# A change to a kernel

A Trainium2 kernel in Tile for eight cores. Each change is traced through the code before it is run; then its result is given, and at the end why.

## The inputs

From the reference program:

~~~python
D_MODEL = 1024
BATCH = 1
SEQ = 512
DEPTH = 2
D_MIX = 1024
MLA_HEADS = 8
QK_NOPE = 64
QK_ROPE = 32
QK_HEAD = QK_NOPE + QK_ROPE
V_HEAD = 64
Q_LORA = 384
KV_LORA = 256
MLA_WIDTH = MLA_HEADS * V_HEAD
ROPE_THETA = 10000.0
Q_BLOCK = 128
POOL_WINDOWS = (2, 4, 8, 16)
POOL_GROUPS = len(POOL_WINDOWS)
POOL_WIDTH = D_MIX - MLA_WIDTH
POOL_GROUP_DIM = POOL_WIDTH // POOL_GROUPS
D_IN = Q_LORA + KV_LORA + QK_ROPE + POOL_WIDTH
D_FF = 2816
EPS = 1e-6
kernel_name = "hybrid_mla_pool_macaron_encoder"
_drawn_inputs = setup_float32
def setup_float32(seed: int = 0) -> dict:
    key = jax.random.key(0)
    ks = jax.random.split(key, 20)
    f32 = jnp.float32
    def w(k, shape, fan_in):
        return jax.random.normal(k, shape, f32) * (fan_in ** -0.5)
    def gain(k, shape):
        return 1.0 + 0.02 * jax.random.normal(k, shape, f32)
    return {
        "x": jax.random.normal(ks[0], (BATCH, SEQ, D_MODEL), f32),
        "ffn1_norm": gain(ks[1], (DEPTH, D_MODEL)),
        "ffn1_w_gu": w(ks[2], (DEPTH, D_MODEL, 2 * D_FF), D_MODEL),
        "ffn1_w_down": w(ks[3], (DEPTH, D_FF, D_MODEL), D_FF),
        "mix_norm": gain(ks[4], (DEPTH, D_MODEL)),
        "w_in": w(ks[5], (DEPTH, D_MODEL, D_IN), D_MODEL),
        "q_lat_norm": gain(ks[6], (DEPTH, Q_LORA)),
        "kv_lat_norm": gain(ks[7], (DEPTH, KV_LORA)),
        "w_uq": w(ks[8], (DEPTH, Q_LORA, MLA_HEADS * QK_HEAD), Q_LORA),
        "w_uk": w(ks[9], (DEPTH, KV_LORA, MLA_HEADS * QK_NOPE), KV_LORA),
        "w_uv": w(ks[10], (DEPTH, KV_LORA, MLA_HEADS * V_HEAD), KV_LORA),
        "q_norm": gain(ks[11], (DEPTH, QK_HEAD)),
        "k_norm": gain(ks[12], (DEPTH, QK_HEAD)),
        "w_pool": w(ks[13], (DEPTH, POOL_GROUPS, POOL_GROUP_DIM, POOL_GROUP_DIM), POOL_GROUP_DIM),
        "pool_scale": gain(ks[14], (DEPTH, POOL_WIDTH)),
        "w_out": w(ks[15], (DEPTH, D_MIX, D_MODEL), D_MIX),
        "ffn2_norm": gain(ks[16], (DEPTH, D_MODEL)),
        "ffn2_w_gu": w(ks[17], (DEPTH, D_MODEL, 2 * D_FF), D_MODEL),
        "ffn2_w_down": w(ks[18], (DEPTH, D_FF, D_MODEL), D_FF),
    }
def setup_float32(seed=0):
    import zlib
    import numpy as np
    out = dict(_drawn_inputs(seed))
    spreads = {}
    factors = {'ffn1_norm': 4.879,
     'mix_norm': 3.926,
     'q_lat_norm': 8.0,
     'kv_lat_norm': 8.0,
     'q_norm': 8.0,
     'k_norm': 8.0,
     'pool_scale': 4.023,
     'ffn2_norm': 6.246}
    for name, (base, spread) in spreads.items():
        noise = np.random.default_rng([zlib.crc32(name.encode()), seed]).standard_normal(out[name].shape)
        drawn = base * np.exp(spread * noise) if base else spread * noise
        out[name] = __import__('jax').numpy.asarray(drawn.astype(out[name].dtype))
    for name, factor in factors.items():
        out[name] = (out[name] * factor).astype(out[name].dtype)
    return out
def setup_inputs():
    return {k: jnp.asarray(v).astype(jnp.bfloat16) for k, v in setup_float32(0).items()}
~~~

## The kernel

This version passes the check below. Parts that the changes do not touch are left out, as marked.

~~~python
import numpy as np
import ml_dtypes
import concourse.bass as bass
from concourse import mybir
ALL = ("core_a", "core_b", "hbm")
BF = mybir.dt.bfloat16
F32 = mybir.dt.float32
F16 = mybir.dt.float16
I32 = mybir.dt.int32
ACT = mybir.ActivationFunctionType
ALU = mybir.AluOpType
AX = mybir.AxisListType
GROUPS = [list(range(8))]
EPS = 1e-6
HID = 352
LAT = {"P": 0.2, "V": 0.13, "S": 0.2, "G": 0.1}
def input_shard_spec():
    return {
        "ffn1_w_down": (None, ALL, None),
        "ffn2_w_down": (None, ALL, None),
        "w_uq": (None, None, ALL),
        "w_uk": (None, None, ALL),
        "w_uv": (None, None, ALL),
        "w_pool": (None, ("core_a", "core_b"), None, "hbm"),
        "pool_scale": (None, ALL),
    }
def _rope_table():
    pos = np.arange(512, dtype=np.float32)
    inv = (10000.0 ** (-np.arange(0, 32, 2, dtype=np.float32) / 32)).astype(np.float32)
    ang = pos[:, None] * inv[None, :]
    c, s = np.cos(ang), np.sin(ang)
    tab = np.concatenate([c, c, -s, s], axis=1).astype(np.float32)
    return np.ascontiguousarray(tab.reshape(4, 128, 64).transpose(1, 0, 2))
def _band_table():
    out = np.zeros((8, 128, 5, 128), np.float32)
    for core in range(8):
# ... lines 37 to 39 left out
        for i in range(512):
            lo, hi = max(i - left, 0), min(i + right + 1, 512)
            full[lo:hi, i] = 1.0 / (hi - lo)
            full[i, i] -= 1.0
        blk = lambda a, b: full[a * 128 : a * 128 + 128, b * 128 : b * 128 + 128]
# ... lines 45 to 47 left out
    def __init__(self):
        self.t = None
class Sched:
    def __init__(self):
        self.free = {"P": 0.0, "V": 0.0, "S": 0.0, "G": 0.0}
        self.threads = []
        self.n = 0
    def spawn(self, gen, t, prio=0):
        ev = Ev()
        self.n += 1
        self._next({"gen": gen, "prio": prio, "n": self.n, "ev": ev}, t, None)
        return ev
    def _next(self, th, t, eng):
        self.now = t + LAT.get(eng, 0.0)
        try:
            th["req"] = th["gen"].send(eng)
        except StopIteration:
            th["ev"].t = self.now
            return
        if isinstance(th["req"], tuple):
            th["req"], th["sp"] = {th["req"][0]: th["req"][1]}, th["req"][2] if len(th["req"]) > 2 else 0
        else:
            th["sp"] = 0
        same = eng == "P" and isinstance(th["req"], dict) and "P" in th["req"]
        th["t"] = t if same else self.now
        self.threads.append(th)
    def run(self):
        while self.threads:
            best = None
            for th in self.threads:
                r = th["req"]
                if isinstance(r, Ev):
                    if r.t is None:
                        continue
                    key = (max(th["t"], r.t), -1, 0, th["n"])
                    eng = None
                elif isinstance(r, float):
                    key, eng = (th["t"] + r, -1, 0, th["n"]), None
                else:
                    eng = min(r, key=lambda e: max(th["t"], self.free[e]) + r[e])
                    key = (max(th["t"], self.free[eng]), th["sp"], th["prio"], th["n"])
                if best is None or key < best[0]:
                    best = (key, th, eng)
            key, th, eng = best
            self.threads.remove(th)
            if eng is None:
                self._next(th, key[0], None)
            else:
                end = key[0] + th["req"][eng]
                self.free[eng] = end
                self._next(th, end, eng)
def kernel(tc, ins, outs):
    nc = tc.nc
    v, s, pe, sp = nc.vector, nc.scalar, nc.tensor, nc.sync
    out = outs[0]
    ident_d = nc.inline_tensor(np.eye(128).astype(ml_dtypes.bfloat16), name="ident_tab")
    rope_d = nc.inline_tensor(_rope_table(), name="rope_tab")
    band_d = nc.inline_tensor(_band_table(), name="band_tab")
    sc = Sched()
    with (
        tc.sbuf_pool(name="const", bufs=1) as cp,
        tc.sbuf_pool(name="wts", bufs=1) as wp,
        tc.sbuf_pool(name="act", bufs=2) as ap,
        tc.sbuf_pool(name="st", bufs=2) as stp,
        tc.psum_pool(name="ps", bufs=1) as pp,
    ):
        def bank(tag, dtype=F32, shape=None):
            return pp.tile(shape or [128, 512], dtype, tag=tag, bufs=1, name="bk" + tag)
        ident = cp.tile([128, 128], BF, name="ident")
        s.dma_start(out=ident[:], in_=ident_d[:, :])
        xrow = [ap.tile([128, 1024], BF, tag=f"fin{j}", bufs=1, name=f"xrow{j}") for j in range(4)]
        sp.dma_start(out=xrow[0][:], in_=ins["x"][0, 0:128, :])
        gsrc = cp.tile([48, 128], BF, name="gsrc")
        for n, key in enumerate(("ffn1_norm", "mix_norm", "ffn2_norm")):
# ... lines 122 to 125 left out
        x0 = cp.tile([128, 4, 128], BF, name="x0")
        id16 = cp.tile([128, 128], F16, name="id16")
        id8 = cp.tile([128, 128], F16, name="id8")
        sel = cp.tile([128, 64], F16, name="sel")
        ones = cp.tile([128, 128], BF, name="ones")
        lones = cp.tile([128, 2], BF, name="lones")
        warm = cp.tile([128, 128], BF, name="warm")
        epsc = cp.tile([128, 2], F32, name="epsc")
        gains = cp.tile([128, 3, 2, 8], F32, name="gains")
        wgu = [wp.tile([128, 8, 2, 384], BF, name=f"wgu{i}") for i in range(3)]
        wdn = [wp.tile([128, 3, 1024], BF, name=f"wdn{i}") for i in range(3)]
# ... lines 137 to 151 left out
        def dn_dmas(f):
            l, key = f // 2, ("ffn1", "ffn2")[f % 2]
            dsrc = ins[key + "_w_down"][l]
            return [
                lambda t=t, k=k: sp.dma_start(out=wdn[f % 3][0:k, t, :], in_=dsrc[t * 128 : t * 128 + k, :])
                for t, k in ((0, 128), (1, 128), (2, 96))
            ]
        rope = cp.tile([128, 4, 64], F32, name="rope")
        band = cp.tile([128, 5, 128], BF, name="band")
        mixw = [{}, {}]
        def mix_dmas(l):
            m, o = mixw[l], []
            def tile(key, shape):
                m[key] = wp.tile(shape, BF, name=f"{key}_{l}")
                return m[key]
            def dma(dst, src, at=None):
                o.append((dst[0:1] if at is None else at, lambda: sp.dma_start(out=dst, in_=src)))
            wic = ins["w_in"][l].rearrange("(c p) n -> p c n", p=128)
            wlt = ins["w_in"][l][:, 0:640].rearrange("(c p) (t n) -> p c t n", p=128, n=128)
            ls = tile("ls", [128, 8, 128])
# ... lines 172 to 175 left out
            row = tile("row", [128, 8, 128])
# ... lines 177 to 198 left out
        def gate(*tiles):
            yield ("G", 0.1)
            for t in tiles:
                nc.gpsimd.memset(t, 0.0)
# ... lines 203 to 216 left out
        def loader():
            for t0, dt, groups in load_plan:
                if t0 > sc.now:
                    yield float(t0 - sc.now)
                for grp in groups:
                    if isinstance(grp, Ev):
                        yield grp
                        continue
                    yield from gate(*[g[0] for g in grp])
                    for g in grp:
                        g[1]()
                    yield float(dt)
        def pairs(items, n):
            return [items[i : i + n] for i in range(0, len(items), n)]
        gud = lambda f: [(wgu[f % 3][0:1, cc * 2, h, 0:1], d) for (cc, h), d in zip(
# ... lines 232 to 241 left out
        def prep_mix(l):
            m = mixw[l]
            E = lambda dv, ds: {"V": dv, "S": ds}
            def ev(e, dst, src, scale=None):
                if e == "S":
                    s.activation(dst, src, ACT.Copy, scale=1.0 if scale is None else scale)
                elif scale is None:
                    v.tensor_copy(dst, src)
                else:
                    v.tensor_scalar(dst, src, scale, None, ALU.mult)
            lg = wp.tile([128, 5], F32, name=f"latgf{l}")
            ev((yield E(0.07, 0.2)), lg[:], m["latg"][:])
            m["uq"] = wp.tile([128, 3, 128], F16, name=f"wuq{l}")
            m["ukv"] = wp.tile([128, 2, 128], F16, name=f"wukv{l}")
# ... lines 256 to 261 left out
            m["ps"] = wp.tile([128, 1], F32, name=f"pscale{l}")
            ev((yield E(0.07, 0.2)), m["ps"][64:128, :], m["psb"][64:128, :])
            g = wp.tile([128, 2, 96], F32, name=f"qkg{l}")
            ev((yield E(0.15, 0.2)), g[:, 0, :], m["qkb"][:, 0, :], 1.0 / 16)
            ev((yield E(0.15, 0.2)), g[:, 1, :], m["qkb"][:, 1, :], float(np.sqrt(96.0)))
            tab = wp.tile([128, 4, 256], F32, name=f"qktab{l}")
# ... lines 268 to 278 left out
        def rsqrt(val, n, o):
            y = stp.tile([128, n], I32, tag=f"rs0_{n}", bufs=4, name="rs0")
            yield ("V", 0.08)
            v.tensor_scalar(y[:], val.bitcast(I32), -0.5, float(0x5F1FFFF9), ALU.mult, ALU.add)
            y = y[:].bitcast(F32)
            for it, (k0, k1) in enumerate(((-0.703952253, 0.703952253 * 2.38924456), (-0.5, 1.5))):
                a = stp.tile([128, n], F32, tag=f"rsa_{n}", bufs=4, name="rsa")
                b = stp.tile([128, n], F32, tag=f"rsb_{n}", bufs=4, name="rsb")
                y1 = stp.tile([128, n], F32, tag=f"rsy_{n}_{it}", bufs=4, name="rsy")
                yield ("V", 0.08)
                v.tensor_tensor(a[:], y, y, ALU.mult)
                yield ("V", 0.08)
                v.scalar_tensor_tensor(b[:], a[:], k0, val, ALU.mult, ALU.mult)
                yield ("V", 0.08)
                v.scalar_tensor_tensor(y1[:], b[:], k1, y, ALU.add, ALU.mult)
                y = y1[:]
            o[0] = y
# ... lines 296 to 304 left out
        def buffer(kind, j):
            if kind in ("aa", "ao"):
                return ap.tile([128, 8, 128], F16, tag="recv", bufs=8, name="recv")
            if kind in ("xm", "xf"):
                return ap.tile([128, 8, 128], F16, tag="xa", bufs=12, name="xa")
            if kind == "la":
                return ap.tile([128, 5, 128], F16, tag=f"la{j}", bufs=1, name="la")
            return ap.tile([128, 8, 128], BF, tag=f"fin{j}", bufs=1, name="fin")
# ... lines 313 to 325 left out
        def broadcast(key, src, out, **pat):
            yield opened[key]
            yield ("G", 0.1)
            dst = cur["buf"].pop(key)
            sem = cur["sem"][key]
            inc = cur["cc"].remote_dma_broadcast_einops(dst[:], src, remote_sem=sem, **pat)
            cur["cc"].wait_inc(sem, inc, acquire=[dst[:]])
            out.append(dst)
            if not cur["buf"]:
                cur["cm"].__exit__(None, None, None)
                open_block()
        def copy(e, dst, src, **kw):
            if e == "S":
                s.activation(dst, src, ACT.Copy, **kw)
            else:
                v.tensor_copy(dst, src)
        xT, xa = {}, {}
        def norm_gather(j, kind, l):
            x = xT[j]
            sq = ap.tile([128, 8, 16], BF, tag=f"sq{j}", bufs=1, name="sq")
            yield ("S", 0.2)
            s.activation(sq[:], x[:], ACT.Square)
            xg = ap.tile([128, 8, 16], F32, tag=f"xg{j}", bufs=1, name="xg")
            g = gains[:, kind, l, :].unsqueeze(2).to_broadcast([128, 8, 16])
            def gained():
                yield gready
                yield ("V", 0.2)
                v.tensor_tensor(xg[:], x[:], g, ALU.mult)
            sc.spawn(gained(), sc.now - 0.15, -1)
            ps = bank(f"a{j}", F32, [128, 16])
            yield ("P", 0.25, -2)
            for c in range(8):
                pe.matmul(ps[:], lhsT=ones[:], rhs=sq[:, c, :], start=(c == 0), stop=(c == 7))
            val = stp.tile([128, 16], F32, tag="val", bufs=4, name="val")
            yield ("V", 0.08)
            v.tensor_scalar(val[:], ps[:], 1.0 / 1024, EPS, ALU.mult, ALU.add)
            o = [None]
            yield from rsqrt(val[:], 16, o)
            xn = ap.tile([128, 8, 16], F16, tag=f"xn{j}", bufs=2, name="xn")
            yield ("V", 0.2)
            v.tensor_tensor(xn[:], xg[:], o[0].unsqueeze(1).to_broadcast([128, 8, 16]), ALU.mult)
            o = []
            key = (("xm", l) if kind == 1 else ("xf", 2 * l + kind // 2), j)
            yield from broadcast(key, xn[:].rearrange("p c r -> p (c r)"), o, repeat="R p f -> S p R f")
            dst = o[0]
            xa[j] = lambda c: dst[:, :, c * 16 : c * 16 + 16]
            yield 1.7
        def first_norm(j):
            xr = xrow[j]
            junk = ap.tile([128, 1024], BF, tag=f"part{j}", bufs=1, name="xjunk")
            ss = stp.tile([128, 1], F32, tag="xss", bufs=4, name="xss")
            yield ("S", 1.0)
            s.activation(junk[:], xr[:], ACT.Square, accum_out=ss[:])
            val = stp.tile([128, 1], F32, tag="xval", bufs=4, name="xval")
            yield ("V", 0.08)
            v.tensor_scalar(val[:], ss[:], 1.0 / 1024, EPS, ALU.mult, ALU.add)
            o = [None]
            yield from rsqrt(val[:], 1, o)
            xs = ap.tile([128, 8, 128], F16, tag="recv", bufs=8, name="xs")
            yield ("V", 0.35)
            v.tensor_scalar(xs[:].rearrange("p c d -> p (c d)"), xr[:], o[0], None, ALU.mult)
            pt = bank(f"a{j}", F16, [128, 8, 128])
            dst = ap.tile([128, 8, 128], F16, tag="xa", bufs=12, name="xa")
            g = gains[:, 0, 0, :]
            yield gready
            evs = []
            def ev_v():
                yield ("V", 0.62)
                v.tensor_tensor(
                    dst[:, 0:4, :], pt[:, 0:4, :], g[:, 0:4].unsqueeze(2).to_broadcast([128, 4, 128]), ALU.mult
                )
            def ev_s():
                for c in range(4, 8):
                    yield ("S", 0.2)
                    s.activation(dst[:, c, :], pt[:, c, :], ACT.Copy, scale=g[:, c : c + 1])
            for hf in range(2):
                yield ("P", 0.45)
                for c in range(hf * 4, hf * 4 + 4):
                    pe.transpose(pt[:, c, :], xs[:, c, :], id16[:])
                evs.append(sc.spawn((ev_v, ev_s)[hf](), sc.now))
            for e in evs:
                yield e
            xa[j] = lambda c: dst[:, c, :]
        def load_xT(j):
            pt = bank(f"b{j}", BF, [128, 128])
            yield ("P", 0.1)
            pe.transpose(pt[:], x0[:, j, :], ident[:])
            t = ap.tile([128, 8, 16], F32, tag=f"xT{j}", bufs=2, name="xT")
            yield ("V", 0.2)
            v.tensor_copy(t[:], pt[:].rearrange("p (r c) -> p c r", c=8))
            xT[j] = t
        def evac_reduce(key, j, mm, dur, idm, pr, last=False, on_pe=True):
            part = ap.tile([128, 8, 8, 16], F16, tag=f"part{j}", bufs=1, name="part")
            evs = []
            def evac(ps, hf, eng):
                e = yield (eng or {"S": 0.48, "V": 0.6})
                src = ps[:].rearrange("p c (S r) -> p S c r", r=16)
                copy(e, part[:, :, hf * 4 : hf * 4 + 4, :], src)
            for hf in range(2):
                ps = bank(("a", "b")[hf] + str(j), F32, [128, 4, 128])
                yield ("P", dur * 4, pr)
                for c in range(4):
                    mm(ps[:, c, :], hf * 4 + c)
                evs.append(sc.spawn(evac(ps, hf, None), sc.now))
            yield evs[0]
            yield evs[1]
            o = []
            yield from broadcast((key, j), part[:].rearrange("p S c r -> p S (c r)"), o, rearrange="R p S f -> S p R f")
            recv = o[0]
            arrive = sc.now + 1.6
            if j not in xT:
                yield from load_xT(j)
            yield float(max(0.0, arrive - sc.now))
            if on_pe:
                red = bank(f"a{j}", F32, [128, 128])
                yield ("P", 0.53, -1)
                for r in range(8):
                    pe.matmul(red[:], lhsT=idm[:], rhs=recv[:, r, :], start=(r == 0), stop=(r == 7))
            else:
                red = ap.tile([128, 128], F32, tag=f"red{j}", bufs=1, name="red")
                yield ("V", 1.14)
                v.tensor_reduce(red[:], recv[:].rearrange("p R f -> p f R"), AX.X, ALU.add)
            k = 8.0 if idm is id8 and not on_pe else 1.0
            yield ("V", 0.2)
            rv = red[:].rearrange("p (c r) -> p c r", c=8)
            if last:
                xo = ap.tile([128, 16, 8], BF, tag=f"xo{j}", bufs=1, name="xo")
                v.scalar_tensor_tensor(xo[:].rearrange("p r c -> p c r"), rv, k, xT[j][:], ALU.mult, ALU.add)
                xT[j] = xo
                return
            xn = ap.tile([128, 8, 16], F32, tag=f"xT{j}", bufs=2, name="xT")
            v.scalar_tensor_tensor(xn[:], rv, k, xT[j][:], ALU.mult, ALU.add)
            xT[j] = xn
        def ffn(f, j, last=False):
            pr = 10 + 10 * f
            w, x = wgu[f % 3], xa[j]
            gp, up = bank(f"a{j}", F32, [128, 3, 128]), bank(f"b{j}", F32, [128, 3, 128])
            th = ap.tile([128, 3, 128], F32, tag="th", bufs=3, name="th")
            sg = ap.tile([128, 3, 128], F32, tag="sg", bufs=3, name="sg")
            h = ap.tile([128, 3, 128], F16, tag=f"h{j}", bufs=1, name="h")
            def silu(t0, t1):
                n = t1 - t0
                yield ("S", 0.05 + 0.105 * n)
                s.activation(th[:, t0:t1], gp[:, t0:t1], ACT.Tanh, scale=0.5)
                yield ("V", 0.06 + 0.135 * n)
                v.scalar_tensor_tensor(sg[:, t0:t1], th[:, t0:t1], 1.0, gp[:, t0:t1], ALU.add, ALU.mult)
                yield ("V", 0.06 + 0.135 * n)
                v.scalar_tensor_tensor(h[:, t0:t1], sg[:, t0:t1], 1.0 / 32, up[:, t0:t1], ALU.mult, ALU.mult)
            evs = []
            for t in range(3):
                for hh, ps in ((0, gp), (1, up)):
                    yield ("P", 0.53, pr)
                    for c in range(8):
                        pe.matmul(
                            ps[:, t, :],
                            lhsT=w[:, c, hh, t * 128 : t * 128 + 128],
                            rhs=x(c),
                            start=(c == 0),
                            stop=(c == 7),
                        )
                if t == 1:
                    evs.append(sc.spawn(silu(0, 2), sc.now))
                if t == 2:
                    evs.append(sc.spawn(silu(2, 3), sc.now))
            yield evs[0]
            yield evs[1]
            if f == 0 and j == 3:
                ffn0_done.t = sc.now
            if j == 1 and f % 2 == 0:
                pgo[f // 2].t = sc.now
            def mm(ps, c):
                for t in range(3):
                    k = 128 if t < 2 else 96
                    pe.matmul(
                        ps,
                        lhsT=wdn[f % 3][0:k, t, c * 128 : c * 128 + 128],
                        rhs=h[0:k, t, :],
                        start=(t == 0),
                        stop=(t == 2),
                    )
            yield from evac_reduce(("aa", f), j, mm, 0.2, id8, pr - 5, last)
        pgo = [Ev(), Ev()]
        mx = []
        for l in range(2):
            d = {"front": [Ev() for _ in range(4)], "prow_ev": [Ev() for _ in range(4)]}
            d["prow"] = wp.tile([128, 4, 128], F16, name=f"prow{l}")
            d["qT"] = wp.tile([128, 4, 128], F16, name=f"qT{l}")
            d["kT"] = wp.tile([128, 4, 128], F16, name=f"kT{l}")
            d["vb"] = wp.tile([128, 4, 66], F16, name=f"vb{l}")
            d["qk"] = wp.tile([128, 4, 2, 97], F16, name=f"qk{l}")
            nc.gpsimd.memset(d["kT"][96:97, :, :], -1.0)
            nc.gpsimd.memset(d["vb"][:, :, 64:65], 1.0)
            mx.append(d)
        def front(l, j):
            m, d, x = mixw[l], mx[l], xa[j]
            lsq = ap.tile([128, 5, 128], BF, tag=f"lsq{j}", bufs=1, name="lsq")
            def prow(zt):
                zr = bank(f"b{j}", F32, [128, 128])
                yield ("P", 0.07, 1)
                pe.matmul(zr[:], lhsT=zt, rhs=id16[:], start=True, stop=True)
                yield ("S", 0.16)
                s.activation(d["prow"][:, j, :], zr[:], ACT.Copy)
            def z(ps, w):
                for c in range(8):
                    pe.matmul(ps, lhsT=w[:, c, :], rhs=x(c), start=(c == 0), stop=(c == 7))
            pr = 18 + 20 * l
            zb = bank(f"b{j}", F32, [128, 2, 128])
            yield ("P", 0.53, pr - 3)
            z(zb[:, 0, :], m["ls"])
            lb = ap.tile([128, 2, 128], F16, tag=f"lb{j}", bufs=1, name="lb")
            e = yield {"S": 0.16, "V": 0.2}
            copy(e, lb[:, 0, :], zb[:, 0, :])
            o = []
            yield from broadcast(
                (("la", l), j), lb[0:80, 0, :], o, repeat="R (t j) f -> S (R j) t f", sizes={"t": 5}
            )
            la = o[0]
            arrive = sc.now + 1.7
            yield ("P", 0.53, pr)
            z(zb[:, 1, :], m["row"])
            e = yield {"S": 0.16, "V": 0.2}
            copy(e, lb[:, 1, :], zb[:, 1, :])
            kpe, zt = lb[:, 0, :], lb[:, 1, :]
            ep = sc.spawn(prow(zt), sc.now)
            yield float(max(0.0, arrive - sc.now))
            def squares():
                yield ("V", 0.4)
                v.tensor_tensor(lsq[:], la[:], la[:], ALU.mult)
            sqd = sc.spawn(squares(), sc.now)
            ph = bank(f"a{j}", F32, [128, 322])
            yield ("P", 0.45, 1)
            for t in range(3):
                pe.matmul(ph[:, 0:128], lhsT=la[:, t, :], rhs=m["uq"][:, t, :], start=(t == 0), stop=(t == 2))
            for t in range(2):
                pe.matmul(ph[:, 192:320], lhsT=la[:, 3 + t, :], rhs=m["ukv"][:, t, :], start=(t == 0), stop=(t == 1))
            pe.matmul(ph[:, 128:192], lhsT=kpe, rhs=sel[:], start=True, stop=True)
            ph_done = sc.now
            yield sqd
            yield ("P", 0.1, 1)
            for o, a, n in ((320, 0, 3), (321, 3, 2)):
                for t in range(n):
                    pe.matmul(
                        ph[:, o : o + 1],
                        lhsT=lsq[:, a + t, :],
                        rhs=lones[:, o - 320 : o - 319],
                        start=(t == 0),
                        stop=(t == n - 1),
                    )
            ss = stp.tile([128, 4], F32, tag="ss", bufs=4, name="ss")
            tq = ap.tile([128, 256], F32, tag="tq", bufs=4, name="tq")
            def sumsq(col, lo, hi):
                junk = ap.tile([128, 96], BF, tag="junk", bufs=4, name="junk")
                yield ("S", 0.25)
                s.activation(junk[:, 0 : hi - lo], ph[:, lo:hi], ACT.Square, accum_out=ss[:, col : col + 1])
            def gainrope():
                yield ("V", 0.34)
                v.tensor_tensor(tq[:], ph[:, 0:256], m["tab"][:, j, :], ALU.mult)
                pv = tq[:, 64:192].rearrange("p (a b) -> p a b", a=2)
                yield ("V", 0.1)
                v.tensor_tensor(pv[:, :, 0:32], pv[:, :, 0:32], pv[:, :, 32:64], ALU.add)
            t0 = ph_done
            eq = [sc.spawn(sumsq(*a), t0) for a in ((1, 128, 160), (2, 192, 256), (0, 0, 96))]
            val = stp.tile([128, 3], F32, tag="val3", bufs=4, name="val3")
            tt = stp.tile([128, 4], F32, tag="tt", bufs=4, name="tt")
            yield ("V", 0.08)
            v.tensor_tensor(tt[:, 0:2], ph[:, 320:322], epsc[:], ALU.add)
            yield ("V", 0.08)
            v.tensor_copy(val[:, 1:2], tt[:, 1:2])
            eg = sc.spawn(gainrope(), sc.now)
            for e in eq:
                yield e
            yield ("V", 0.08)
            v.scalar_tensor_tensor(tt[:, 2:3], ss[:, 1:2], tt[:, 1:2], ss[:, 2:3], ALU.mult, ALU.add)
            yield ("V", 0.08)
            v.scalar_tensor_tensor(val[:, 0:1], tt[:, 0:1], EPS, ss[:, 0:1], ALU.mult, ALU.add)
            yield ("V", 0.08)
            v.scalar_tensor_tensor(val[:, 2:3], tt[:, 1:2], 96.0 * EPS, tt[:, 2:3], ALU.mult, ALU.add)
            o = [None]
            yield from rsqrt(val[:], 3, o)
            r = o[0]
            qk = d["qk"]
            yield eg
            def kscale():
                yield ("V", 0.08)
                v.scalar_tensor_tensor(tt[:, 3:4], r[:, 2:3], tt[:, 1:2], r[:, 1:2], ALU.mult, ALU.mult)
                yield ("V", 0.08)
                v.tensor_scalar(qk[:, j, 1, 64:96], tq[:, 128:160], tt[:, 3:4], None, ALU.mult)
            ek = sc.spawn(kscale(), sc.now)
            def vscale():
                yield ("S", 0.2)
                s.activation(d["vb"][:, j, 0:64], ph[:, 256:320], ACT.Copy, scale=r[:, 1:2])
            def qscale():
                yield ("V", 0.1)
                v.tensor_scalar(qk[:, j, 0, 0:96], tq[:, 0:96], r[:, 0:1], None, ALU.mult)
            eqs = sc.spawn(qscale(), sc.now)
            yield ("S", 0.2)
            s.activation(qk[:, j, 1, 0:64], tq[:, 192:256], ACT.Copy, scale=r[:, 2:3])
            evv = sc.spawn(vscale(), sc.now)
            yield ek
            yield eqs
            yield ep
            pt = bank(f"b{j}", F16, [96, 2, 128])
            yield ("P", 0.14, 1)
            pe.transpose(pt[:, 1, :], qk[:, j, 1, 0:96], id16[:])
            pe.transpose(pt[:, 0, :], qk[:, j, 0, 0:96], id16[:])
            yield ("S", 0.16)
            s.activation(d["kT"][0:96, j, :], pt[:, 1, :], ACT.Copy)
            yield ("V", 0.12)
            v.tensor_copy(d["qT"][0:96, j, :], pt[:, 0, :])
            yield evv
        def attend(l, j):
            m, d = mixw[l], mx[l]
            qk, qT, kT, vb, prow = d["qk"], d["qT"], d["kT"], d["vb"], d["prow"]
            ay = ap.tile([128, 128], F16, tag=f"ay{j}", bufs=1, name="ay")
            def pool():
                pm = bank(f"b{j}", F32, [128, 128])
                terms = [(j, 0 if j == 0 else (2 if j == 3 else 1))]
                if j < 3:
                    terms.append((j + 1, 3))
                if j > 0:
                    terms.append((j - 1, 4))
                yield ("P", 0.2, 3)
                for n, (jj, b) in enumerate(terms):
                    pe.matmul(pm[:], lhsT=prow[:, jj, :], rhs=band[:, b, :], start=(n == 0), stop=(n == len(terms) - 1))
                mxd = ap.tile([128, 128], F16, tag="mxd", bufs=4, name="mxd")
                yield ("S", 0.16)
                s.activation(mxd[:], pm[:], ACT.Copy)
                py = bank(f"b{j}", F32, [128, 128])
                yield ("P", 0.07, 3)
                pe.matmul(py[64:128, :], lhsT=m["pool"][:], rhs=mxd[:], start=True, stop=True)
                yield ("S", 0.25)
                s.activation(ay[64:128, :], py[64:128, :], ACT.Copy, scale=m["ps"][64:128, :])
            pd = sc.spawn(pool(), sc.now, 3)
            ps = bank(f"a{j}", F32, [128, 512])
            yield ("P", 0.27, 2)
            pe.matmul(ps[:], lhsT=qT[0:96, j, :], rhs=kT[0:96, :, :], start=True, stop=True)
            yield ("V", 0.6)
            v.tensor_reduce(qk[:, j, 0, 96:97], ps[:], AX.X, ALU.max)
            pt = bank(f"a{j}", F16, [97, 128])
            yield ("P", 0.07, 1)
            pe.transpose(pt[:], qk[:, j, 0, :], id16[:])
            yield ("V", 0.1)
            v.tensor_copy(qT[96:97, j, :], pt[96:97, :])
            yield pd
            st = bank(f"b{j}", F32, [128, 4, 128])
            yield ("P", 0.27, 1)
            for t in range(4):
                pe.matmul(st[:, t, :], lhsT=kT[0:97, t, :], rhs=qT[0:97, j, :], start=True, stop=True)
            pT = ap.tile([128, 4, 128], F16, tag=f"pT{j}", bufs=1, name="pT")
            yield ("S", 0.48)
            s.activation(pT[:], st[:], ACT.Exp, scale=16.0)
            po = bank(f"a{j}", F32, [128, 65])
            yield ("P", 0.15, 1)
            for t in range(4):
                pe.matmul(po[:], lhsT=pT[:, t, :], rhs=vb[:, t, 0:65], start=(t == 0), stop=(t == 3))
            rc = stp.tile([128, 1], F32, tag="rc", bufs=4, name="rc")
            yield ("V", 0.07)
            v.reciprocal(rc[:], po[:, 64:65])
            av = ap.tile([128, 64], F16, tag="av", bufs=4, name="av")
            yield ("V", 0.12)
            v.tensor_scalar(av[:], po[:, 0:64], rc[:], None, ALU.mult)
            pa = bank(f"a{j}", F16, [64, 128])
            yield ("P", 0.07, 1)
            pe.transpose(pa[:], av[:], id16[:])
            yield ("V", 0.12)
            v.tensor_copy(ay[0:64, :], pa[:])
            def mm(dst, c):
                pe.matmul(dst, lhsT=m["out"][:, c * 128 : c * 128 + 128], rhs=ay[:], start=True, stop=True)
            yield from evac_reduce(("ao", l), j, mm, 0.07, id16, 4)
        gready = Ev()
        def consts():
# ... lines 697 to 700 left out
            v.memset(lones[:, 1:2], 1.0 / 256)
            v.memset(epsc[:, 0:1], 96.0 * EPS)
            v.memset(epsc[:, 1:2], EPS)
            gps = bank("b0", BF, [128, 48])
            yield ("P", 0.1)
            pe.transpose(gps[:], gsrc[:], ident[0:48, 0:48])
# ... lines 707 to 716 left out
        def chunk(j):
# ... lines 718 to 739 left out
            xr = ap.tile([128, 128], BF, tag=f"xr{j}", bufs=1, name="xr")
# ... lines 741 to 756 left out
        def keep_warm(begin, end):
            if begin is not None:
                yield begin
            ps = bank("b0", F32, [128, 128])
            while end.t is None:
                yield ("P", 0.1, 99)
                if end.t is None:
                    pe.matmul(ps[:], lhsT=warm[:], rhs=warm[:], start=True, stop=True)
        def late(gen, t):
            yield t
            yield from gen
        ET = mybir.EngineType
# ... lines 769 to 780 left out
~~~

## The check

Each version is built for the chip and then run in the instruction-level simulator with its race detector on. The run must end, and the outputs must be finite and agree with the reference within bounds. A version can fail by a data race, a semaphore race, a deadlock, NaN or inf, wrong values, a read of memory that it has not written, or a refusal by the build. The simulator fills memory that was never written with NaN and refuses most reads of bytes that still belong to an earlier tile. Tile gives a tile its slot at its first write; tiles of one tag take their slots in the order in which the code first writes them, while other ready work may be reordered; a deadlock over slots is found when the kernel is built.

## Change 1, to the kernel above

~~~diff
--- before.py
+++ after.py
@@ -52,18 +52,25 @@
         self.free = {"P": 0.0, "V": 0.0, "S": 0.0, "G": 0.0}
         self.threads = []
         self.n = 0
-    def spawn(self, gen, t, prio=0):
+        self.prio = 0
+        self.hold = None
+    def spawn(self, gen, t, prio=None):
         ev = Ev()
+        prio = self.prio if prio is None else prio
         self.n += 1
         self._next({"gen": gen, "prio": prio, "n": self.n, "ev": ev}, t, None)
         return ev
     def _next(self, th, t, eng):
         self.now = t + LAT.get(eng, 0.0)
+        caller, self.prio = self.prio, th["prio"]
+        now = self.now
         try:
             th["req"] = th["gen"].send(eng)
         except StopIteration:
-            th["ev"].t = self.now
+            th["ev"].t = now
             return
+        finally:
+            self.prio, self.now = caller, now
         if isinstance(th["req"], tuple):
             th["req"], th["sp"] = {th["req"][0]: th["req"][1]}, th["req"][2] if len(th["req"]) > 2 else 0
         else:
@@ -84,6 +91,10 @@
                 elif isinstance(r, float):
                     key, eng = (th["t"] + r, -1, 0, th["n"]), None
                 else:
+                    if self.hold not in (None, th["prio"]):
+                        r = {e: d for e, d in r.items() if e != "V"}
+                        if not r:
+                            continue
                     eng = min(r, key=lambda e: max(th["t"], self.free[e]) + r[e])
                     key = (max(th["t"], self.free[eng]), th["sp"], th["prio"], th["n"])
                 if best is None or key < best[0]:
@@ -364,6 +375,8 @@
             xn = ap.tile([128, 8, 16], F16, tag=f"xn{j}", bufs=2, name="xn")
             yield ("V", 0.2)
             v.tensor_tensor(xn[:], xg[:], o[0].unsqueeze(1).to_broadcast([128, 8, 16]), ALU.mult)
+            if kind == 1 and j == 3:
+                sc.hold = None
             o = []
             key = (("xm", l) if kind == 1 else ("xf", 2 * l + kind // 2), j)
             yield from broadcast(key, xn[:].rearrange("p c r -> p (c r)"), o, repeat="R p f -> S p R f")
@@ -384,25 +397,25 @@
             xs = ap.tile([128, 8, 128], F16, tag="recv", bufs=8, name="xs")
             yield ("V", 0.35)
             v.tensor_scalar(xs[:].rearrange("p c d -> p (c d)"), xr[:], o[0], None, ALU.mult)
-            pt = bank(f"a{j}", F16, [128, 8, 128])
+            pta, ptb = bank(f"a{j}", F16, [128, 5, 128]), bank(f"b{j}", F16, [128, 3, 128])
             dst = ap.tile([128, 8, 128], F16, tag="xa", bufs=12, name="xa")
             g = gains[:, 0, 0, :]
             yield gready
             evs = []
             def ev_v():
-                yield ("V", 0.62)
+                yield ("V", 0.76, -1)
                 v.tensor_tensor(
-                    dst[:, 0:4, :], pt[:, 0:4, :], g[:, 0:4].unsqueeze(2).to_broadcast([128, 4, 128]), ALU.mult
+                    dst[:, 0:5, :], pta[:], g[:, 0:5].unsqueeze(2).to_broadcast([128, 5, 128]), ALU.mult
                 )
             def ev_s():
-                for c in range(4, 8):
-                    yield ("S", 0.2)
-                    s.activation(dst[:, c, :], pt[:, c, :], ACT.Copy, scale=g[:, c : c + 1])
-            for hf in range(2):
-                yield ("P", 0.45)
-                for c in range(hf * 4, hf * 4 + 4):
-                    pe.transpose(pt[:, c, :], xs[:, c, :], id16[:])
-                evs.append(sc.spawn((ev_v, ev_s)[hf](), sc.now))
+                for c in range(3):
+                    yield ("S", 0.25, -1)
+                    s.activation(dst[:, 5 + c, :], ptb[:, c, :], ACT.Copy, scale=g[:, 5 + c : 6 + c])
+            for lo, hi, ps, ev in ((0, 5, pta, ev_v), (5, 8, ptb, ev_s)):
+                yield ("P", 0.1 * (hi - lo), -1)
+                for c in range(lo, hi):
+                    pe.transpose(ps[:, c - lo, :], xs[:, c, :], id16[:])
+                evs.append(sc.spawn(ev(), sc.now))
             for e in evs:
                 yield e
             xa[j] = lambda c: dst[:, c, :]
@@ -436,6 +449,8 @@
             if j not in xT:
                 yield from load_xT(j)
             yield float(max(0.0, arrive - sc.now))
+            if j == 3 and key[0] == "aa" and key[1] in (0, 2):
+                sc.hold = sc.prio
             if on_pe:
                 red = bank(f"a{j}", F32, [128, 128])
                 yield ("P", 0.53, -1)
@@ -459,34 +474,35 @@
         def ffn(f, j, last=False):
             pr = 10 + 10 * f
             w, x = wgu[f % 3], xa[j]
-            gp, up = bank(f"a{j}", F32, [128, 3, 128]), bank(f"b{j}", F32, [128, 3, 128])
+            ba, bb = bank(f"a{j}", F32, [128, 2, 2, 128]), bank(f"b{j}", F32, [128, 2, 1, 128])
             th = ap.tile([128, 3, 128], F32, tag="th", bufs=3, name="th")
             sg = ap.tile([128, 3, 128], F32, tag="sg", bufs=3, name="sg")
             h = ap.tile([128, 3, 128], F16, tag=f"h{j}", bufs=1, name="h")
-            def silu(t0, t1):
+            def silu(t0, t1, ps):
                 n = t1 - t0
                 yield ("S", 0.05 + 0.105 * n)
-                s.activation(th[:, t0:t1], gp[:, t0:t1], ACT.Tanh, scale=0.5)
+                s.activation(th[:, t0:t1], ps[:, 0], ACT.Tanh, scale=0.5)
                 yield ("V", 0.06 + 0.135 * n)
-                v.scalar_tensor_tensor(sg[:, t0:t1], th[:, t0:t1], 1.0, gp[:, t0:t1], ALU.add, ALU.mult)
+                v.scalar_tensor_tensor(sg[:, t0:t1], th[:, t0:t1], 1.0, ps[:, 0], ALU.add, ALU.mult)
                 yield ("V", 0.06 + 0.135 * n)
-                v.scalar_tensor_tensor(h[:, t0:t1], sg[:, t0:t1], 1.0 / 32, up[:, t0:t1], ALU.mult, ALU.mult)
+                v.scalar_tensor_tensor(h[:, t0:t1], sg[:, t0:t1], 1.0 / 32, ps[:, 1], ALU.mult, ALU.mult)
             evs = []
             for t in range(3):
-                for hh, ps in ((0, gp), (1, up)):
+                for hh in range(2):
+                    ps = ba[:, hh, t, :] if t < 2 else bb[:, hh, 0, :]
                     yield ("P", 0.53, pr)
                     for c in range(8):
                         pe.matmul(
-                            ps[:, t, :],
+                            ps,
                             lhsT=w[:, c, hh, t * 128 : t * 128 + 128],
                             rhs=x(c),
                             start=(c == 0),
                             stop=(c == 7),
                         )
                 if t == 1:
-                    evs.append(sc.spawn(silu(0, 2), sc.now))
+                    evs.append(sc.spawn(silu(0, 2, ba), sc.now))
                 if t == 2:
-                    evs.append(sc.spawn(silu(2, 3), sc.now))
+                    evs.append(sc.spawn(silu(2, 3, bb), sc.now))
             yield evs[0]
             yield evs[1]
             if f == 0 and j == 3:
@@ -520,7 +536,12 @@
             m, d, x = mixw[l], mx[l], xa[j]
             lsq = ap.tile([128, 5, 128], BF, tag=f"lsq{j}", bufs=1, name="lsq")
             def prow(zt):
-                zr = bank(f"b{j}", F32, [128, 128])
+                za = bank(f"a{j}", F32, [128, 128])
+                yield ("P", 0.53, pr)
+                z(za[:], m["row"])
+                e = yield {"S": 0.16, "V": 0.2}
+                copy(e, zt, za[:])
+                zr = bank(f"a{j}", F32, [128, 128])
                 yield ("P", 0.07, 1)
                 pe.matmul(zr[:], lhsT=zt, rhs=id16[:], start=True, stop=True)
                 yield ("S", 0.16)
@@ -529,22 +550,18 @@
                 for c in range(8):
                     pe.matmul(ps, lhsT=w[:, c, :], rhs=x(c), start=(c == 0), stop=(c == 7))
             pr = 18 + 20 * l
-            zb = bank(f"b{j}", F32, [128, 2, 128])
+            zb = bank(f"b{j}", F32, [128, 128])
             yield ("P", 0.53, pr - 3)
-            z(zb[:, 0, :], m["ls"])
+            z(zb[:], m["ls"])
             lb = ap.tile([128, 2, 128], F16, tag=f"lb{j}", bufs=1, name="lb")
             e = yield {"S": 0.16, "V": 0.2}
-            copy(e, lb[:, 0, :], zb[:, 0, :])
+            copy(e, lb[:, 0, :], zb[:])
             o = []
             yield from broadcast(
                 (("la", l), j), lb[0:80, 0, :], o, repeat="R (t j) f -> S (R j) t f", sizes={"t": 5}
             )
             la = o[0]
             arrive = sc.now + 1.7
-            yield ("P", 0.53, pr)
-            z(zb[:, 1, :], m["row"])
-            e = yield {"S": 0.16, "V": 0.2}
-            copy(e, lb[:, 1, :], zb[:, 1, :])
             kpe, zt = lb[:, 0, :], lb[:, 1, :]
             ep = sc.spawn(prow(zt), sc.now)
             yield float(max(0.0, arrive - sc.now))
@@ -552,14 +569,13 @@
                 yield ("V", 0.4)
                 v.tensor_tensor(lsq[:], la[:], la[:], ALU.mult)
             sqd = sc.spawn(squares(), sc.now)
-            ph = bank(f"a{j}", F32, [128, 322])
+            ph = bank(f"b{j}", F32, [128, 322])
             yield ("P", 0.45, 1)
             for t in range(3):
                 pe.matmul(ph[:, 0:128], lhsT=la[:, t, :], rhs=m["uq"][:, t, :], start=(t == 0), stop=(t == 2))
             for t in range(2):
                 pe.matmul(ph[:, 192:320], lhsT=la[:, 3 + t, :], rhs=m["ukv"][:, t, :], start=(t == 0), stop=(t == 1))
             pe.matmul(ph[:, 128:192], lhsT=kpe, rhs=sel[:], start=True, stop=True)
-            ph_done = sc.now
             yield sqd
             yield ("P", 0.1, 1)
             for o, a, n in ((320, 0, 3), (321, 3, 2)):
@@ -571,24 +587,27 @@
                         start=(t == 0),
                         stop=(t == n - 1),
                     )
+            kv = ap.tile([128, 322], F32, tag="kv", bufs=4, name="kv")
+            yield ("S", 0.33, -1)
+            s.activation(kv[:], ph[:], ACT.Copy)
             ss = stp.tile([128, 4], F32, tag="ss", bufs=4, name="ss")
             tq = ap.tile([128, 256], F32, tag="tq", bufs=4, name="tq")
             def sumsq(col, lo, hi):
                 junk = ap.tile([128, 96], BF, tag="junk", bufs=4, name="junk")
                 yield ("S", 0.25)
-                s.activation(junk[:, 0 : hi - lo], ph[:, lo:hi], ACT.Square, accum_out=ss[:, col : col + 1])
+                s.activation(junk[:, 0 : hi - lo], kv[:, lo:hi], ACT.Square, accum_out=ss[:, col : col + 1])
             def gainrope():
                 yield ("V", 0.34)
-                v.tensor_tensor(tq[:], ph[:, 0:256], m["tab"][:, j, :], ALU.mult)
+                v.tensor_tensor(tq[:], kv[:, 0:256], m["tab"][:, j, :], ALU.mult)
                 pv = tq[:, 64:192].rearrange("p (a b) -> p a b", a=2)
                 yield ("V", 0.1)
                 v.tensor_tensor(pv[:, :, 0:32], pv[:, :, 0:32], pv[:, :, 32:64], ALU.add)
-            t0 = ph_done
+            t0 = sc.now
             eq = [sc.spawn(sumsq(*a), t0) for a in ((1, 128, 160), (2, 192, 256), (0, 0, 96))]
             val = stp.tile([128, 3], F32, tag="val3", bufs=4, name="val3")
             tt = stp.tile([128, 4], F32, tag="tt", bufs=4, name="tt")
             yield ("V", 0.08)
-            v.tensor_tensor(tt[:, 0:2], ph[:, 320:322], epsc[:], ALU.add)
+            v.tensor_tensor(tt[:, 0:2], kv[:, 320:322], epsc[:], ALU.add)
             yield ("V", 0.08)
             v.tensor_copy(val[:, 1:2], tt[:, 1:2])
             eg = sc.spawn(gainrope(), sc.now)
@@ -613,7 +632,7 @@
             ek = sc.spawn(kscale(), sc.now)
             def vscale():
                 yield ("S", 0.2)
-                s.activation(d["vb"][:, j, 0:64], ph[:, 256:320], ACT.Copy, scale=r[:, 1:2])
+                s.activation(d["vb"][:, j, 0:64], kv[:, 256:320], ACT.Copy, scale=r[:, 1:2])
             def qscale():
                 yield ("V", 0.1)
                 v.tensor_scalar(qk[:, j, 0, 0:96], tq[:, 0:96], r[:, 0:1], None, ALU.mult)
@@ -624,15 +643,18 @@
             yield ek
             yield eqs
             yield ep
-            pt = bank(f"b{j}", F16, [96, 2, 128])
+            ptk, ptq = bank(f"a{j}", F16, [96, 128]), bank(f"b{j}", F16, [96, 128])
             yield ("P", 0.14, 1)
-            pe.transpose(pt[:, 1, :], qk[:, j, 1, 0:96], id16[:])
-            pe.transpose(pt[:, 0, :], qk[:, j, 0, 0:96], id16[:])
-            yield ("S", 0.16)
-            s.activation(d["kT"][0:96, j, :], pt[:, 1, :], ACT.Copy)
+            pe.transpose(ptk[:], qk[:, j, 1, 0:96], id16[:])
+            pe.transpose(ptq[:], qk[:, j, 0, 0:96], id16[:])
+            def kT():
+                yield ("S", 0.16)
+                s.activation(d["kT"][0:96, j, :], ptk[:], ACT.Copy)
+            ekt = sc.spawn(kT(), sc.now)
             yield ("V", 0.12)
-            v.tensor_copy(d["qT"][0:96, j, :], pt[:, 0, :])
+            v.tensor_copy(d["qT"][0:96, j, :], ptq[:])
             yield evv
+            yield ekt
         def attend(l, j):
             m, d = mixw[l], mx[l]
             qk, qT, kT, vb, prow = d["qk"], d["qT"], d["kT"], d["vb"], d["prow"]
~~~

### Trace

1. Hunks in order.
- Sched: `prio` is inherited from the spawning thread, `self.now` is restored after a send, and a new `hold` strips "V" from requests of threads with another prio.
- norm_gather: `sc.hold = None` after the `xn` write, for kind 1 and j 3.
- first_norm: `pt` (a{j}) is split into `pta` (a{j}, 5 blocks) and `ptb` (b{j}, 3 blocks).
- evac_reduce: `sc.hold = sc.prio` for j 3 and f 0 or 2.
- ffn: `gp`/`up` become `ba` [128,2,2,128] and `bb` [128,2,1,128].
- front: the row projection moves into `prow` on a{j}, and `ph` moves to b{j}.
- front: a new SBUF tile `kv` [128,322] F32 with bufs 4 replaces the later reads of `ph`.
- front: `ptk` (a{j}) and `ptq` (b{j}) replace `pt`, and the kT copy becomes a thread.

2. Sched basics. `_next` sets `self.prio` to the thread's prio, sends, and restores it in `finally`. A spawn during the send sees the parent's prio unless one is given. On StopIteration, `th["ev"].t = now` uses the local saved before the send, and `return` still runs `finally`. Nothing here touches the chip; it decides the order in which Python emits instructions. That order matters, because Tile derives its dependencies from it.

3. first_norm. `pta` takes 5·128·2 = 1280 bytes and `ptb` takes 768, each inside a 2 KiB bank. Blocks c = 0..4 go to `pta[:, c, :]`, and c = 5, 6, 7 go to `ptb[:, 0..2, :]`. `ev_v` writes dst 0:5 and `ev_s` writes dst 5+c for c = 0, 1, 2, so all eight blocks are covered. The gain slices 0:5 and 5+c:6+c match. Two banks also keep PE and the evacuating engines apart. For j = 0, `ptb` now shares tag b0 with `gps` and with keep_warm's `ps`. `gps` is transposed before the gains can be made, and `yield gready` stands before the transposes. The arguments of keep_warm are among the omitted lines, so its end relative to `ptb` stays open.

4. ffn. `ba` is 2·2·128·4 = 2048 bytes, exactly one bank, and `bb` is 1024. At t = 0 and 1 the targets are `ba[:, hh, t, :]`; at t = 2 the target is `bb[:, hh, 0, :]`. silu(0,2) reads `ps[:, 0]` as [128,2,128], matching `th[:, 0:2]`. silu(2,3) reads [128,1,128], matching `th[:, 2:3]`. Each 8-matmul group closes before the next one in its bank starts, so the clearing of has_written bits by a start, which the Trainium skill's PSUM page says covers the whole bank, harms no open sum. Each VectorE instruction has one PSUM input, which is legal. Closed.

5. front banks. `zb` on b{j} is written and copied out before `ph` on b{j} is first written. `za` and then `zr` use a{j}, with `copy(e, zt, za[:])` between them, so `lb[:, 1, :]` is written before zr's matmul reads it. `pr` and `z` are closures assigned before `prow` is spawned. `ptk` on a{j} comes after `yield ep`, so `zr` has been emptied. `ptq` on b{j} comes after `ph`, whose only reader is now the `kv` copy. No later write returns to an older tile of either tag.

6. kv. Is every column of `ph` written before `s.activation(kv[:], ph[:], ACT.Copy)`? The ranges are 0:128 (uq), 128:192 (sel), 192:320 (ukv), and 320 and 321 (squares), so all 322 are. sumsq, gainrope, tt and vscale are emitted after that copy. `kv` adds 4·1288 = 5152 bytes per partition before padding; the total cannot be formed with wts lines missing. The kT thread is awaited by `yield ekt`. Closed.

7. Now the hold. In evac_reduce for ("aa", 0) and j = 3, `sc.hold = sc.prio` stores the prio p of chunk 3's thread. Chunk 3 then emits the reduction matmuls (or a V reduce, its own prio) and the residual add, and goes on to norm_gather(3, 1, 0). The release is there: `if kind == 1 and j == 3: sc.hold = None`, placed after the `v.tensor_tensor(xn[:], xg[:], ...)` line.

8. Who writes `xg`? Only `gained()`, spawned as `sc.spawn(gained(), sc.now - 0.15, -1)`. The explicit -1 is not replaced by inheritance, since `prio is None` is false. gained stops at `yield gready` (already set), is resumed by the Ev branch, and then asks for `("V", 0.2)`. In `run`, `self.hold not in (None, th["prio"])` with hold = p and prio = -1 is true whenever p is not -1. r becomes {} and the thread is skipped by `continue`.

9. Does norm_gather wait for gained? The returned Ev is dropped. The main generator goes on: ("P", 0.25, -2), ("V", 0.08) for val, rsqrt with 7 V requests, then ("V", 0.2). All carry prio p, so all are granted. Before the change, gained won V during the matmul or rsqrt chain, because its time was earlier and its prio lower. Now it cannot be picked at any of those turns. The emission order for j = 3 is: val, 7 rsqrt ops, `xn = xg * r`, hold = None, and only then `xg = x * g`.

10. Does any line rescue it? The value p comes from the spawn of the chunk, which is in omitted lines. A default spawn at top level gives `self.prio` = 0, and an index-like prio gives another value; only exactly -1 would admit gained. Could the scheduler find nothing runnable and stop instead? No, as chunk 3 itself always has an allowed request. Could `xg` hold old data? Its tag is `xg3` with bufs 1, and this is its first use (kind 1, l 0, after f 0), so nothing was ever written under that tag. Tile makes no read wait for a write that the code emits afterwards.

11. Other chunks under the hold: if they share prio p, their gained threads are stalled in the same way while their main threads proceed. If their prios differ, both stall, and gained goes first on release through its earlier time or lower prio. For f = 2 the pattern of step 9 repeats with l = 1.

12. Weighing. Steps 3 to 6 close, apart from the unseen keep_warm end, which is only a possible slot cycle on b0. The fault of step 9 is met for every chunk prio except -1 and does not depend on chip timing: chunk 3's first mix norm multiplies an `xg` that no earlier instruction has written. The forecast is a read of never-written memory, ahead of any NaN reaching an output.

Verdict before the run: it reads memory that it has not written, or goes out of bounds (chance of passing: 14 in 100).

### Result

The version read memory that it had not written, or went out of bounds.

~~~text
concourse.bass_interp.WorkerFailure: Worker process crashed during simulation: 1 (exit code 1), 2 (exit code 1), 3 (exit code 1), 5 (exit code 1), 6 (exit code 1), 7 (exit code 1), 8 (exit code 1)
Worker 1 raised RuntimeError: Attempt to read data for sbuf tensor xg_1060 (id: 193) accessed memory that's uninitialized
(The other workers' errors are in this exception's `raised`, and on stderr.)
~~~

## Trying a fix

Steps 8 and 9 found this fault. The uninitialized `xg_1060` reported by worker 1 is the tile named `xg`; likely it is chunk 3's, whose `gained()` the hold excludes. The repair must grant that write and make `xn` wait for it: inherited prio, `sp` of -1 for precedence, and the awaited event.

~~~diff
--- before.py
+++ after.py
@@ -361,7 +361,7 @@
             def gained():
                 yield gready
-                yield ("V", 0.2)
+                yield ("V", 0.2, -1)
                 v.tensor_tensor(xg[:], x[:], g, ALU.mult)
-            sc.spawn(gained(), sc.now - 0.15, -1)
+            xgd = sc.spawn(gained(), sc.now - 0.15)
             ps = bank(f"a{j}", F32, [128, 16])
             yield ("P", 0.25, -2)
@@ -374,4 +374,5 @@
             yield from rsqrt(val[:], 16, o)
             xn = ap.tile([128, 8, 16], F16, tag=f"xn{j}", bufs=2, name="xn")
+            yield xgd
             yield ("V", 0.2)
             v.tensor_tensor(xn[:], xg[:], o[0].unsqueeze(1).to_broadcast([128, 8, 16]), ALU.mult)
~~~

`gained()` now carries the holder's prio, so the hold admits it, and `yield xgd` puts the `xg` write before `xn` in every chunk. The scheduler cannot stall on it, since `gready` is set and V is open to that prio. No memory is added. The failing version was built, so its order held no slot deadlock. The remaining risk is a second fault behind the crash, or a slot cycle from the shifted order. Chance of passing: 85 in 100.

The patched version passed the check.

The run confirms that the awaited, grantable write closes the fault; the patched version was not run on a chip. The patch cures it and keeps the hold. It gives up the explicit prio of -1 of `gained()`, which ranks after time and `sp` in the scheduler's key and for which `sp` of -1 stands in. It lets no chunk emit `xn` before its gain multiply. No hunk was tested alone, so the need for `sp` is not proven.

## Why change 1 failed

Rule, from the code: the emission order is the program, and between threads that run side by side an earlier time or a lower prio does not fix it; a `yield` on an event does. Before the change there was no hold, and an earlier time and lower prio gave `gained` the VectorE turn ahead of the reader. That was precedence, not a wait. A chip would be harmed too: the multiply into `xn` precedes the write of `xg` in VectorE's own stream, so `xn` would come from leftover SBUF bytes (not run).

The trace in hindsight. The forecast was right, by the real cause. Steps 8 and 9 decided it, and both hold. Recounted: 1 + 2·3 = 7 V requests in rsqrt, 322·4 = 1288 bytes and, before padding, 4·1288 = 5152 bytes for `kv`, 2048 bytes for `ba`, 1280 and 768 for the split transposes. Step 10 rested on the omitted spawn of `chunk`; the message, a read of an unwritten `xg`, agrees with a prio other than -1, though it prints neither the prio nor the chunk. Step 3 left a possible slot cycle on b0 open through keep_warm's unseen arguments; the patched version keeps those lines and passes, so there is none in it. It also keeps `kv`, so the space doubt of step 6 is settled.

To carry over. When a change to an emission-time scheduler can withhold an engine by thread priority, list every helper whose priority can differ from the holder's and check that the reader of its output yields on its event. Where the release of the hold comes after that reader, check also that the helper can be granted while the hold lasts.
